# A change to a kernel

A Trainium2 kernel in raw Bass. Each change is traced through the code before it is run; then its result is given, and at the end why.

## The inputs

From the reference program:

~~~python
D_MODEL = 2048
BATCH = 1
SEQ = 256
DEPTH = 2
GRID_W = 64
CTX_LEN = 256
HEAD_DIM = 128
Q_BLOCK = 128
ROPE_BASE = 10000.0
EPS = 1e-6
NEG_INF = -1e30
A_HEADS = 8
A_QK_DIM = 64
A_V_DIM = 128
B_HEADS = 8
B_KV_HEADS = 2
WINDOW = 128
NBAND = (WINDOW + Q_BLOCK - 1) // Q_BLOCK
PAD = NBAND * Q_BLOCK
BAND = (2 * NBAND + 1) * Q_BLOCK
C_HEADS = 8
C_KV_HEADS = 2
D_HEADS = 8
D_Q_RANK = 512
D_KV_RANK = 256
D_NOPE = 128
D_ROPE = 64
D_V = 128
A_Q = A_HEADS * 2 * A_QK_DIM
A_K = A_HEADS * 2 * A_QK_DIM
A_V = A_HEADS * A_V_DIM
A_IN = A_Q + A_K + A_V
B_Q = B_HEADS * HEAD_DIM
B_K = B_KV_HEADS * HEAD_DIM
B_V = B_KV_HEADS * HEAD_DIM
B_IN = B_Q + B_K + B_V
C_Q = C_HEADS * HEAD_DIM
C_K = C_KV_HEADS * HEAD_DIM
C_V = C_KV_HEADS * HEAD_DIM
C_IN = C_Q + C_K + C_V
D_IN = D_Q_RANK + D_KV_RANK + D_ROPE
MIX_WIDTH = A_HEADS * A_V_DIM + B_HEADS * HEAD_DIM
EVEN_IN = A_IN + B_IN + MIX_WIDTH
ODD_IN = C_IN + D_IN + MIX_WIDTH
N_EVEN = (DEPTH + 1) // 2
N_ODD = DEPTH // 2
def setup_inputs(seed=0):
    out = dict(first_inputs(seed))
    for name, value in second_inputs(seed + 1).items():
        if name != "x":
            out[name + "_2"] = value
    return out
def setup_inputs(seed=0):
    import zlib
    import numpy as np
    out = dict(_drawn_inputs(seed))
    spreads = {}
    factors = {'b_mod': 5.052,
     'norm_g': 7.54,
     'a_lam_q1': 8.0,
     'a_lam_q2': 4.723,
     'a_lam_k2': 2.693,
     'a_sub_g': 8.0,
     'b_sink': 8.0,
     'c_q_g': 8.0,
     'c_k_g': 8.0,
     'd_q_a_g': 8.0,
     'd_kv_a_g': 8.0,
     'd_w_q_b': 3.287,
     'norm0_2': 4.109,
     'norm1_2': 5.623,
     'norm_f_2': 2.742}
    for name, (base, spread) in spreads.items():
        noise = np.random.default_rng([zlib.crc32(name.encode()), seed]).standard_normal(out[name].shape)
        drawn = base * np.exp(spread * noise) if base else spread * noise
        out[name] = __import__('jax').numpy.asarray(drawn.astype(out[name].dtype))
    for name, factor in factors.items():
        out[name] = (out[name] * factor).astype(out[name].dtype)
    return out
~~~

## The kernel

This version passes the check below. Parts that the changes do not touch are left out, as marked.

~~~python
import itertools
import math
from contextlib import ExitStack
import concourse.bass as bass
from concourse import mybir
import numpy as np
F32 = mybir.dt.float32
F32R = mybir.dt.float32r
ACT = mybir.ActivationFunctionType
ALU = mybir.AluOpType
AX = mybir.AxisListType
P = 128
DM = 2048
KT_ = DM // P
# ... lines 15 to 18 left out
BIG = 1e30
# ... lines 20 to 22 left out
GROUP = 2
RAW = 6
# ... lines 25 to 33 stand in the diff
    tok = np.arange(SEQ)
    def table(ang, copies):
        c, s = np.cos(ang).astype(f), np.sin(ang).astype(f)
        return (np.tile(np.concatenate([c, c], 1), (1, copies)),
                np.tile(np.concatenate([-s, s], 1), (1, copies)))
# ... lines 39 to 53 left out
    def two_rows(a):
        return np.concatenate([a[0:P, 0:P], a[P:2 * P, :]], 1)
    causal = two_rows(np.where(k <= q, 0, BIG))
# ... lines 57 to 76 stand in the diff
class Mixer:
    def __init__(self, heads, q, k, v, units, scale, rope, group, ycol, src, tq, tk):
        self.heads, self.q, self.k, self.v, self.units, self.scale = heads, q, k, v, units, scale
        self.rope, self.group, self.ycol, self.src, self.tq, self.tk = rope, group, ycol, src, tq, tk
# ... lines 81 to 84 left out
MIX = {
# ... lines 86 to 96 left out
class Chunk:
    def __init__(self, name, kind, w, c0, W, T, ks=None, lhs="h", dst=None, dcol=None, layer=0, ycol=None, block=None, row=None, scaled=None, flip=None, pieces=1):
        self.name, self.kind, self.w, self.c0, self.W, self.T = name, kind, w, c0, W, T
        self.ks = list(range(KT_)) if ks is None else ks
        self.lhs, self.dst, self.dcol, self.layer, self.ycol = lhs, dst, c0 if dcol is None else dcol, layer, ycol
        self.block, self.row, self.scaled = block, row, scaled
        self.flip, self.pieces = flip, pieces
        self.groups, self.end = [], {}
class Group:
    def __init__(self, n, ch, j, q0):
        self.n, self.ch, self.j, self.q0 = n, ch, j, q0
        self.ks = ch.ks[GROUP * j:GROUP * j + GROUP]
        self.quanta = 1 if ch.kind == "mod" else ch.T
        self.q1 = q0 + self.quanta
        self.split_at = 0
        self.macs = []
class Work:
    def __init__(self):
        self.groups, self.slots, self.chunks, self.sides, self.C, self.cut = [], [], [], [], {}, []
# ... lines 116 to 121 left out
        for n, g in enumerate(self.cut):
            g.s = n
            g.split_at = max(self.cut[n - SPLIT].q1 if n >= SPLIT else 0, self.groups[max(0, g.n - AHEAD)].q0 + 1)
            if self.C["a_q0"].q0 + 16 < g.q0 < self.C["y0_3"].q0:
# ... lines 126 to 132 stand in the diff
        for n, g in enumerate(self.loads):
            g.n = n
# ... lines 135 to 139 left out
    def put(self, ch, j):
        g = Group(len(self.groups), ch, j, len(self.slots))
        self.groups.append(g)
        if not ch.groups:
            self.chunks.append(ch)
            self.C[ch.name] = ch
            ch.q0 = g.q0
        ch.groups.append(g)
        for t in range(g.quanta):
            self.quantum(g, t)
    def quantum(self, g, t):
        self.slots.append((g, t))
        g.q1 = g.ch.q1 = len(self.slots)
        g.ch.end[t] = len(self.slots)
# ... lines 154 to 159 stand in the diff
        if slot < b0:
            return 1 + slot % 2
# ... lines 162 to 167 left out
        if slot < C["out0_3"].q1 - 7:
            p = (slot - C["y0_3"].q0) % 32
# ... lines 170 to 183 stand in the diff
            if late:
                slot, used = max(slot, self.sides[i - 1].macs_end + (9 if self.sides[i - 1].row is None else 1)), 0
            elif i and slot + 4 > taken_a:
                same = [p for p in self.sides[max(0, i - 2):i] if p.acc == (3 if i % 2 == 0 and slot > free_c else 2)]
                if same and same[-1].macs_end + 9 > slot:
                    slot, used = same[-1].macs_end + 9, 0
            for j in range(KT_ // GROUP):
# ... lines 191 to 193 left out
                for K, v in itertools.product(g.ks, ch.lanes):
                    while used >= self.room(slot):
                        slot, used = slot + 1, 0
# ... lines 197 to 203 left out
            elif ch.macs_end + 9 < taken_a:
                ch.acc = i % 2
            elif i % 2 == 0 and ch.mac0 > free_c and ch.macs_end + 9 < taken_c:
# ... lines 207 to 212 stand in the diff
            while self.loads[n].ch.kind in ("mod", "side") or self.loads[n].split_at <= g.q0 - LEAD:
                n += 1
# ... lines 215 to 228 left out
    def layers(self):
        def mod(name, l, n, kind="mod", **kw):
# ... lines 231 to 245 stand in the diff
        self.sides += [mod(f"gate1_{n}", 1, 8 + n, "side", row=n) for n in range(4)]
        self.run(b_q1)
# ... lines 248 to 259 left out
        c_q0, c_q1 = (Chunk(f"c_q{n}", "u", "o_w_in", 512 * n, 512, 2, dst="u1", layer=1) for n in range(2))
# ... lines 261 to 289 left out
        for n in range(4):
            ch = Chunk(f"out3_{n}", "res", "w_out1_2", 512 * n, 512, 2, lhs="y", layer=3)
# ... lines 292 to 302 stand in the diff
            i = i + ch.T if ch.T == 2 else 0
            if ch.kind in ("u", "gate"):
# ... lines 305 to 311 left out
        ch = self.C[name]
# ... lines 313 to 317 left out
        self.key = (m, n, u)
        self.X = f"X{i % 2}"
# ... lines 320 to 322 left out
        self.key = (m, n)
        self.units = []
class Plan:
# ... lines 326 to 329 left out
        self.W = W
# ... lines 331 to 338 left out
    def add(self, slot, name, *key):
        assert 0 <= slot < self.W.NS, (slot, name, key)
        self.at[slot].append((name, *key))
    def attend(self, m, score, lead, heads=None):
        M = MIX[m]
        slow = 1 if m in ("a", "f") else 0
        for n in range(M.heads) if heads is None else heads:
            new = n % M.group == 0
            kv = self.heads[-1].kv + (1 if new else 0) if self.heads else 0
            h = Head(len(self.heads), m, n, kv, new)
# ... lines 349 to 368 stand in the diff
                self.add(s0 - lead["front"], "front_q", m, n)
                self.add(s0 - lead["front"], "front_copy", "front_q", m, n)
# ... lines 371 to 397 left out
    def stick(self, h, s):
# ... lines 399 to 403 left out
        for o, name in ((0, "g_score"), (1, "g_soft"), (2, "g_log"), (5, "g_sum"), (6, "g_less"), (7, "g_exp"), (9, "g_pv"), (10, "g_finish")):
            self.add(s + o, name, h.n)
# ... lines 406 to 419 stand in the diff
                if ch.layer < 2:
                    add(max(ch.q0 + 1, C[f"out{ch.layer}_{int(ch.name[-1]) - 1}"].q1 + 3 if ch.name[-1] != "0" else 0), "gate", ch.name)
# ... lines 422 to 425 left out
        add(17, "root", "n0", 0)
        add(18, "x_scale", 0)
# ... lines 428 to 434 stand in the diff
        add(first, "tables", "b")
        self.attend("b", lambda n, u: first + 20 + 4 * (4 * n + u), lead)
# ... lines 437 to 445 left out
        for i, K in enumerate(last.ks):
# ... lines 447 to 449 left out
        q1, lat = C["out0_3"].q1, C["out0_3"].end[1]
# ... lines 451 to 480 left out
        q1 = C["out1_3"].q1
# ... lines 482 to 513 left out
        q1 = C["out2_3"].q1
# ... lines 515 to 528 left out
        q1 = C["out3_3"].q1
# ... lines 530 to 538 left out
                add(q1 + (3 if t else 1 if n == 3 else -1), "x_out", t, n)
    def beside(self):
# ... lines 541 to 547 stand in the diff
            if K == 0 and v == 0:
                add(slot - 3 if before is None else max(slot - 12, before + 3), "bias", ch.name)
                before = slot
        free = [s for s in range(W.NS) if not any(e[0] == "pv" for e in self.at[s])]
        for ch in W.sides:
# ... lines 553 to 569 left out
    def turns(self):
# ... lines 571 to 578 left out
        self.bank = {}
        def use(bank, *key):
            self.bank[key] = bank
            take(bank, *key)
        use("Y", "setup_c")
        for q, todo in enumerate(self.at):
            for e in todo:
# ... lines 586 to 598 left out
                elif name in ("cols", "fold", "fold_row"):
                    use("O", *e)
# ... lines 601 to 607 stand in the diff
                    use(("X0", "O")[key[2]] if key[0] == 0 else "pp3", *e)
                elif name in ("lat_turn", "kpe_turn", "fl_sum"):
# ... lines 610 to 616 left out
                elif name == "g_sum":
                    use("X1", *e)
                elif name == "g_pv":
# ... lines 620 to 626 stand in the diff
        self.stored, self.half_before = {}, {}
        last = [None, None, None]
        for ch in self.W.chunks:
# ... lines 630 to 637 left out
def build(nc, D, out):
    W = Work()
    C, groups, slots, NQ, NS = W.C, W.groups, W.slots, W.NQ, W.NS
# ... lines 641 to 646 left out
    exp_n, max_n, prob_n, a_n, scale_n, mod_n = {}, {}, {}, {}, {}, {}
    for x in sorted(plan.units, key=lambda x: nth.get(("exp", *x.key), 0)):
        if x.m in "befh":
            exp_n[x.key] = len(exp_n) + 1
        if x.m in "acd":
            max_n[x.key] = len(max_n) + 1
# ... lines 653 to 662 stand in the diff
        for e in todo:
            if e[0] == "mac":
# ... lines 665 to 669 left out
    for n, ch in enumerate(W.sides):
# ... lines 671 to 689 left out
    dram = {n: nc.dram_tensor(f"scratch_{n}", shape, F32, kind="Internal").ap() for n, shape in {
# ... lines 691 to 695 left out
    with ExitStack() as ctx:
        def sb(name, shape, dt=F32):
            return ctx.enter_context(nc.sbuf_tensor(name, shape, dt))
        def psum(name, shape):
            return ctx.enter_context(nc.psum_tensor(name, shape, F32))
        def sem(name):
            return ctx.enter_context(nc.semaphore(name))
# ... lines 703 to 706 left out
        w_hi = sb("w_hi", [P, SPLIT, GROUP * 512], F32R)
        w_lo = sb("w_lo", [P, SPLIT, GROUP * 512], F32R)
# ... lines 709 to 715 stand in the diff
        stat = sb("stat", [P, 240])
        arena = sb("arena", [P, 9728])
        pp = psum("pp", [P, 4, 512])
        pX = psum("pX", [P, 2, 512])
        pY = psum("pY", [P, 512])
        pO = psum("pO", [P, 512])
        bank = {**{f"pp{t}": pp[:, t, :] for t in range(4)}, "X0": pX[:, 0, :], "X1": pX[:, 1, :], "Y": pY[:, :], "O": pO[:, :]}
        ident, tri_ge, tri_le, ones_mat = (keep[:, c:c + P] for c in (C_ID, C_GE, C_LE, C_ONES))
# ... lines 724 to 726 left out
        freed = {b: sem(f"freed_{b}") for b in bank}
# ... lines 728 to 730 left out
        bias_here = sem("bias_here")
        scale_made = sem("scale_made")
        x_here, squared, meaned, rooted, diag_made, x_scaled = (sem(n) for n in ("x_here", "squared", "meaned", "rooted", "diag_made", "x_scaled"))
        x_again, cleared = [sem(f"x_again{n}") for n in range(4)], sem("cleared")
# ... lines 735 to 780 left out
        iw, ik2, ikT, relu, acc, work = at(7552, 2, 16), at(7584, 2, 128), at(7840, 256), at(8096, 2, 512), at(9120, 384), at(7584, 256)
# ... lines 782 to 788 left out
        SS = {"n0": (0, 4, 1), "n1": (4, 4, 4), "d": (20, 6, 1), "f1": (26, 2, 4), "n2": (34, 2, 4), "n3": (42, 2, 4), "f2": (50, 2, 4)}
        RS = {"n0": 0, "n1": 4, "d": 8, "f1": 14, "n2": 16, "n3": 18, "f2": 20}
# ... lines 791 to 798 left out
        half = {2: stat[:, 232:234], 3: stat[:, 234:236]}
        f2_before = stat[:, 236:238]
        per_tok = D["per_token"].rearrange("(t p) n -> p t n", p=P)
        def raw_of(g):
            return raw[:, g.slot, :] if g.slot < RAW else at(2048 + 1024 * (g.slot - RAW), 1024)
# ... lines 804 to 816 left out
        def freed_from(b, key):
            return freed[b], turn[b, key] + 1
# ... lines 819 to 823 left out
        def maced_all(ch, v=None):
# ... lines 825 to 827 left out
        class Own:
            def __init__(self, eng, s):
                self.eng, self.s, self.n = eng, s, 0
            def link(self, ins):
                ins.then_inc(self.s, 1)
                self.n += 1
                self.eng.wait_ge(self.s, self.n)
        stores = {}
        for ch in W.chunks:
            if ch.kind == "u":
                stores[ch.name] = plan.stored[ch.name]
        def chunk_for(m, n):
# ... lines 840 to 844 left out
                return f"kv_b{n // 2}"
            if m == "g":
# ... lines 847 to 853 stand in the diff
            n_kv[h.kv % 2] += 16 if h.new else 0
            n_k[h.kv % 2] += 0 if not h.new else 32 if h.m == "a" else 16
# ... lines 856 to 864 left out
        def fronts(copy, eng, which, m, n):
# ... lines 866 to 869 left out
            if which == "front_k":
                if h.kv >= 2:
                    eng.wait_ge(*score_done(plan.last_of_kv[h.kv - 2]))
                copy(KT[:, h.kv % 2, :], b, 1.0).then_inc(freed[name], 1)
# ... lines 874 to 901 left out
        block = ctx.enter_context(nc.Block())
        @block.sync
        def _(sp):
# ... lines 905 to 907 left out
            for g in W.loads:
# ... lines 909 to 920 left out
                src = weights[ch.w][g.ks[0] * P:(g.ks[0] + GROUP) * P, ch.c0:ch.c0 + ch.W]
                sp.dma_start(raw_of(g)[:, 0:GROUP * ch.W].rearrange("p (k n) -> p k n", n=ch.W),
                             src.rearrange("(k p) n -> p k n", p=P)).then_inc(raw_here[g.slot], 16)
# ... lines 924 to 931 left out
        def _(pool):
            def tokens(src, c, T, w=128):
                return src[0:T * P, c:c + w].rearrange("(t p) n -> p t n", p=P)
            def setup():
                gains = [(D["norm_g"][0:1], 0, 16), (D["norm_g"][1:2], 16, 16), (D["norm0_2"].rearrange("(a n) -> a n", a=1), 32, 16),
                         (D["norm1_2"].rearrange("(a n) -> a n", a=1), 48, 16), (D["d_q_a_g"][0:1], 64, 4), (D["d_kv_a_g"][0:1], 68, 2),
                         (D["final_g"].rearrange("(a n) -> a n", a=1), 70, 16)]
# ... lines 939 to 946 stand in the diff
                t = 2 * half + 1 if ch.T == 4 else 1
                h = ch.half[half]
                pool.wait_ge(*freed_from(ch.bank[t], ("acc", name, t)))
                if ch.flip:
                    dst = dram[ch.dst][ch.dcol + 256 * half:ch.dcol + 256 * half + 256, :].rearrange("(t p) n -> p t n", p=P)
                    src = ust[:, 2 * h:2 * h + 2, :]
                    pool.dma_start(dst[:, :, 0:512], src).then_inc(stored[h], 16)
                    w = P // (ch.pieces - 1)
                    for p in range(0, P, 2 * w):
                        pool.dma_start(dst[p:p + w, :, 512:768], src[p + w:p + 2 * w, :, 0:256]).then_inc(stored[h], 16)
                        pool.dma_start(dst[p + w:p + 2 * w, :, 512:768], src[p:p + w, :, 0:256]).then_inc(stored[h], 16)
                    return
                pool.dma_start(dram[ch.dst][256 * half:256 * half + 256, ch.dcol:ch.dcol + ch.W].rearrange("(t p) n -> p t n", p=P),
                               ust[:, 2 * h:2 * h + 2, 0:ch.W]).then_inc(stored[h], 16)
            def clear():
                pool.wait_ge(filled["O"], left["O", ("cols", mods[-1])])
                pool.memset(parts[:, :], 0.0).then_inc(parts_clear, 1)
# ... lines 964 to 976 left out
            def gate(name):
# ... lines 978 to 987 left out
                T = ch.T // 2
# ... lines 989 to 992 left out
            def tables(m):
# ... lines 994 to 998 left out
                def rope(dst, n):
# ... lines 1000 to 1126 left out
            def reload(n):
# ... lines 1128 to 1130 left out
                cols = slice(512 * n, 512 * n + 512)
# ... lines 1132 to 1183 left out
        def _(act):
            own = Own(act, own_act)
            def split(g):
# ... lines 1187 to 1190 left out
                act.activation(w_hi[:, g.s % SPLIT, 0:n], raw_of(g)[:, 0:n], ACT.Copy).then_inc(hi_done, 1)
            def setup():
                act.wait_ge(setup_here, 48)
# ... lines 1194 to 1200 stand in the diff
                    if half == 2:
                        act.wait_ge(gate_stored, 192)
                    return
                if p.kind == "u":
                    act.wait_ge(stored[half], stores[p.name][half])
                else:
                    act.wait_ge(gated, nth["gated", p.name, half])
            def evac(name, t):
# ... lines 1209 to 1211 left out
                act.wait_ge(quanta, ch.end[t])
                b = ch.bank[t]
                src, done = bank[b], freed[b]
                if ch.kind == "mod":
                    n = mod_n[name]
                    if n >= 1:
                        act.wait_ge(filled["O"], left["O", ("cols", mods[n - 1])])
                    act.activation(parts[0:BIAS0, :], src[0:BIAS0, :], ACT.Copy).then_inc(done, 1)
                    return
                if ch.kind == "lat":
                    s = t if name == "d_q" else 2 + t
                    n = 512 if name == "d_q" else 256
                    dst = latq[:, t, :] if name == "d_q" else latkv[:, t, :]
# ... lines 1225 to 1231 left out
                scale = 1.0
                if ch.kind == "gate":
                    scale = 0.5
                    if ch.layer == 2:
                        act.wait_ge(n2_scaled, 1)
                        scale = half[2][:, t:t + 1]
                    elif ch.layer == 3:
                        act.wait_ge(n3_halved, 1)
                        scale = half[3][:, t:t + 1]
                    act.activation(ust[:, 2 * h + t % 2, :], src, ACT.Tanh, scale=scale).then_inc(tanhed, 1)
                    return
                if ch.flip == "q":
                    scale = -MIX[name[0]].scale
                if ch.scaled in ("n2",):
                    act.wait_ge(n2_scaled, 1)
                    scale = rs12[:, t:t + 1]
                elif ch.scaled is not None:
                    k = {"dq": "d", "dkv": "d", "n3": "n3"}[ch.scaled]
                    act.wait_ge(rooted, nth["root", k, 0])
                    c = RS[k] + t + (2 if ch.scaled == "dkv" else 0)
                    scale = rs[:, c:c + 1]
                act.activation(ust[:, 2 * h + t % 2, 0:ch.W], src[:, 0:ch.W], ACT.Copy, scale=scale).then_inc(done, 1)
            def fold_row(name):
                ch = C[name]
                act.wait_ge(filled["O"], left["O", ("fold_row", name)])
                if ch.layer or ch.row:
                    act.wait_ge(gate_stored, 128 + 16 * ch.row if ch.layer else 32 * ch.row)
                for v in ch.lanes:
                    ins = act.activation(rows[32 * v:32 * v + 1, :], pO[32 * v:32 * v + 1, :], ACT.Copy)
                ins.then_inc(freed["O"], 1)
            def sq_x(t):
                act.wait_ge(x_here, 32)
                act.wait_ge(filled["X0"], left["X0", ("gains",)])
# ... lines 1265 to 1267 left out
            def x_scale(half):
                if half != 0:
                    return
                act.wait_ge(rooted, nth["root", "n0", 0])
                for t in (0, 1):
                    act.activation(xy[:, t, :], xy[:, t, :], ACT.Copy, scale=rs[:, RS["n0"] + t:RS["n0"] + t + 1]).then_inc(x_scaled, 1)
            def ctx_scale(t, n):
                act.wait_ge(rooted, nth["root", "n1", 1])
                x = xy[:, t, 1024 * n:1024 * n + 1024]
                act.activation(x, x, ACT.Copy, scale=rs[:, RS["n1"] + t:RS["n1"] + t + 1]).then_inc(x_scaled, 1)
            def sq(l, n, t):
                name = {0: "n1", 1: "f1", 2: "n3", 3: "f2"}[l]
                o, _, C4 = SS[name]
# ... lines 1281 to 1289 left out
            def x_turn(l, K, t0):
                key = ("x_turn", l, K, t0)
                b = bank_of[key]
                src = bank[b]
                act.wait_ge(filled[b], left[b, key])
                if l < 2:
                    i = nth[key] - 1
                    if l == 0:
                        act.wait_ge(scale_made, scale_n[f"scale0_{K // 4}"])
                        act.wait_ge(*freed_from("O", ("cols", f"shift0_{K // 4}")))
                        parts = [(K, 0, 0), (K, 256, 1)]
                    else:
                        act.wait_ge(scale_made, 8)
                        act.wait_ge(*freed_from("O", ("fold", "shift1_3", 1)))
                        parts = [(K, 0, t0 // 2), (K + 1, 256, t0 // 2)]
                    if i >= 4:
                        act.wait_ge(h_made, i - 3)
                    for k, o, v in parts:
                        ins = act.activation(TMP[:, i % 4, o:o + 256], src[:, o:o + 256], ACT.Identity,
                                             scale=Gc[:, 16 * l + k, v:v + 1], bias=mod_cols[:, 32 * l + k, v:v + 1])
# ... lines 1310 to 1433 left out
            def x_out_scaled(t, n):
# ... lines 1435 to 1437 left out
                act.activation(x, x, ACT.Copy, scale=rs[:, RS["f2"] + t:RS["f2"] + t + 1]).then_inc(out_act, 1)
# ... lines 1439 to 1443 left out
            ahead = 0
# ... lines 1445 to 1452 left out
        def _(dve):
            own = Own(dve, own_dve)
            def split(g):
                n = GROUP * g.ch.W
# ... lines 1457 to 1464 stand in the diff
                dve.wait_ge(freed["X0"], 1)
                own.link(dve.tensor_tensor(gain_cols[:, 32:48], gain_cols[:, 32:48], gain_cols[:, 70:86], ALU.mult))
            def evac(name, t):
                ch = C[name]
                b = ch.bank[t]
                if ch.kind == "gate":
# ... lines 1471 to 1473 left out
                    dve.scalar_tensor_tensor(z, z, 1.0, bank[b], ALU.add, ALU.mult).then_inc(freed[b], 1)
# ... lines 1475 to 1477 left out
                if ch.layer == 0:
                    dve.wait_ge(x_again[ch.c0 // 512], 32)
                dve.wait_ge(quanta, ch.end[t])
# ... lines 1481 to 1487 left out
            def gated_(name, half_):
# ... lines 1489 to 1494 left out
                for k in range(ch.ycol, ch.ycol + 512, 128):
                    for mm in m:
                        M = MIX[mm]
                        if M.ycol <= k < M.ycol + 128 * M.heads:
# ... lines 1499 to 1501 left out
                            elif mm == "g":
                                dve.wait_ge(*freed_from("O", ("g_pv", n)))
                            else:
                                dve.wait_ge(*freed_from("O", ("pv", mm, n, len(M.units) - 1)))
                if l < 2:
                    t0 = 2 * half_ if l == 0 else 2
                    y = xy[:, t0:t0 + 2, ch.ycol:ch.ycol + 512]
                    dve.scalar_tensor_tensor(y, y, 0.5, ust[:, 2 * half_:2 * half_ + 2, :], ALU.mult, ALU.mult).then_inc(gated, 1)
# ... lines 1510 to 1514 left out
            def scaled_gain(name, key):
                block = C[name].block
                if block % 32 >= 16:
                    dve.wait_ge(*freed_from("O", key))
                    k = 16 * (block // 32) + block % 16
# ... lines 1520 to 1530 stand in the diff
                dve.wait_ge(filled["O"], left["O", key])
                dve.tensor_reduce(mod_cols[:, block:block + 4, v], pO.rearrange("p (a n) -> p a n", n=128), AX.X, ALU.add).then_inc(freed["O"], 1)
                if v:
                    scaled_gain(name, key)
            def mac(name, K, v):
                ch = C[name]
                g = ch.groups[K // GROUP]
                acc, n = accs[C[name].acc][:, v, :], mac_n[name, K, v]
                if K % GROUP == 0 and v == 0:
                    dve.wait_ge(*raw_landed(g))
                if K == 0:
# ... lines 1542 to 1544 left out
                    elif ch.acc == 2:
                        dve.wait_ge(*freed_from(plan.U["b", 7, 3].X, ("score", "b", 7, 3)))
                    elif ch.acc == 3:
                        dve.wait_ge(roped, nth["rope", "a", 7])
                    elif ch.acc == 4:
                        dve.wait_ge(*folded(C["shift1_3"]))
# ... lines 1551 to 1557 stand in the diff
                    x = plan.U["a", n, 3]
                    dve.wait_ge(squares_made, nth["squares", *x.key])
                    dve.tensor_scalar(hms[:, n % 2, 0:4], hss[:, n % 2, 0:4], 1.0 / 128, EPS, ALU.mult, ALU.add).then_inc(meaned, 1)
                    return
                o, T, c = SS[name]
                r = RS[name]
                if name == "d":
                    dve.wait_ge(*freed_from("pp3", ("acc", "d_kv", 3)))
# ... lines 1566 to 1574 left out
                if c > 1:
                    own.link(dve.tensor_reduce(ms_[:, r + t0:r + t1], ss[:, o + c * t0:o + c * t1].rearrange("p (t c) -> p t c", c=c), AX.X, ALU.add))
                    src = ms_[:, r + t0:r + t1]
                else:
                    src = ss[:, o:o + T]
# ... lines 1580 to 1596 left out
            def x_turn(l, K, t0):
# ... lines 1598 to 1855 left out
                    dve.tensor_scalar(xy[:, t, c0:c0 + 128], pO[:, 0:128], rl[:, i, 0:1], None, ALU.mult).then_inc(freed["O"], 1)
# ... lines 1857 to 1873 left out
                dve.tensor_tensor(kpe_lo, pY[:, :].rearrange("p (k n) -> p k n", k=2), kpe_hi.bitcast(F32), ALU.subtract).then_inc(freed["Y"], 1)
# ... lines 1875 to 1935 left out
                dve.tensor_tensor(g_W, z, g_notb, ALU.add).then_inc(freed["X0"], 1)
# ... lines 1937 to 1939 left out
                dve.tensor_tensor(g_W, g_W, pX[:, 1, 0:384], ALU.subtract).then_inc(freed["X1"], 1)
            def g_finish(n):
                dve.wait_ge(filled["O"], left["O", ("g_pv", n)])
                dve.tensor_copy(xy[:, 2:4, 128 * n:128 * n + 128], pO[:, 0:256].rearrange("p (t n) -> p t n", t=2)).then_inc(freed["O"], 1)
# ... lines 1944 to 1955 left out
            ahead = 0
# ... lines 1957 to 1964 left out
        def _(pe):
            def begin(b, *key):
                if turn[b, key]:
                    pe.wait_ge(freed[b], turn[b, key])
                return bank[b]
            def setup():
                pe.wait_ge(setup_here, 48)
                pe.wait_ge(setup_silu, 1)
                pe.wait_ge(cleared, 2)
                pe.transpose(pY[:, 0:32], arena[0:32, 0:128], ident[0:32, 0:32]).then_inc(filled["Y"], 1)
            def gains():
                begin("X0", "gains")
                pe.wait_ge(gains_here, 16 * 7)
                pe.transpose(pX[:, 0, 0:86], arena[0:86, 128:256], ident[0:86, 0:86]).then_inc(filled["X0"], 1)
            def h_ready(ch, K):
# ... lines 1980 to 1990 left out
                if ch.layer == 1:
# ... lines 1992 to 1998 stand in the diff
                if ch.lhs == "kv_b":
                    return 4 + 2 * K + t // 2, 256 + 128 * (t % 2)
                return K, 128 * t
# ... lines 2002 to 2013 stand in the diff
                if ch.kind == "mod":
                    mod_quantum(g)
                    return
                s = g.s % SPLIT
                if t == 0:
                    pe.wait_ge(lo_done, g.s + 1)
                    if ch.kind != "mod" and ch.name in first_users:
                        for K in g.ks:
                            pe.wait_ge(*h_ready(ch, K))
                if g.j == 0:
                    begin(ch.bank[t], "acc", ch.name, t)
                hi = w_hi[:, s, 0:GROUP * ch.W].rearrange("p (k n) -> p k n", n=ch.W)
                lo = w_lo[:, s, 0:GROUP * ch.W].rearrange("p (k n) -> p k n", n=ch.W)
                for k, K in enumerate(g.ks):
                    a, z = g.j == 0 and k == 0, g is ch.groups[-1] and k == GROUP - 1
                    dst = bank[ch.bank[t]][:, 0:ch.W]
                    if ch.flip:
                        cols = slice(P * t, P * t + P)
                        pe.matmul(dst, hi[:, k, cols], hT_hi[:, K, :], start=a, stop=False)
                        pe.matmul(dst, hi[:, k, cols], hT_lo[:, K, :], start=False, stop=False)
                        ins = pe.matmul(dst, lo[:, k, cols], hT_hi[:, K, :], start=False, stop=z)
                        continue
                    kk, o = h_at(ch, K, t)
                    pe.matmul(dst, hT_hi[:, kk, o:o + P], hi[:, k, :], start=a, stop=False)
                    pe.matmul(dst, hT_hi[:, kk, o:o + P], lo[:, k, :], start=False, stop=False)
                    ins = pe.matmul(dst, hT_lo[:, kk, o:o + P], hi[:, k, :], start=False, stop=z)
# ... lines 2040 to 2052 stand in the diff
                pe.wait_ge(*maced_all(C[name], v))
                for k in range(4):
# ... lines 2055 to 2062 left out
            def x_turn(l, K, t0):
# ... lines 2064 to 2291 left out
    arrays, D = {}, {}
# ... lines 2293 to 2296 left out
        D[name] = nc.dram_tensor(f"in_{name}_dram", a.shape, _mybir.dt.from_np(a.dtype), kind="ExternalInput").ap()
# ... lines 2298 to 2301 left out
~~~

## The check

Each version is built for the chip and then run in the instruction-level simulator with its race detector on. The run must end, and the outputs must be finite and agree with the reference within bounds. A version can fail by a data race, a semaphore race, a deadlock, NaN or inf, wrong values, a read of memory that it has not written, or a refusal by the build. The simulator fills memory that was never written with NaN and refuses most reads of bytes that still belong to an earlier tile.

## Change 1, to the kernel above

~~~diff
--- before.py
+++ after.py
@@ -25,9 +25,9 @@
 MORE = 7
 SPLIT = 4
 AHEAD = 3
-EARLY = 3
+EARLY = 5
 LEAD = 3
-NMOD, BIAS0 = 24, 98
+NMOD, BIAS0 = 12, 100
 EVEN1, ODD1, EVEN2, ODD2 = 6656, 4416, 6992, 8200
 def shape_constants():
     f = np.float32
@@ -57,20 +57,13 @@
     dilated = two_rows(np.where(weight > 0, 0, BIG))
     i, j = np.arange(P)[:, None], np.arange(P)[None, :]
     before = np.concatenate([i < tok[None, :], i < np.arange(P)[None, :]], 1)
-    sel = np.zeros((P, 2 * NMOD + 256), f)
-    for b in (0, 32, 64, 96):
-        for v in range(2):
-            sel[b + v, v:2 * NMOD:2] = 1
-            sel[b + v, 2 * NMOD + 128 * v:2 * NMOD + 128 * v + 128] = 1
-    for n in range(NMOD):
-        sel[BIAS0 + n, 2 * n:2 * n + 2] = 1
     turned = [t.T for r in (ropes[0:2], ropes[2:4]) for t in r]
-    per_part = np.concatenate([i == j, i >= j, i <= j, i >= 0 * j, sel, before, np.where(before, 0, -BIG),
+    per_part = np.concatenate([i == j, i >= j, i <= j, i >= 0 * j, before, np.where(before, 0, -BIG),
                                causal, dilated, two_rows(weight), *turned], 1).astype(f)
     return per_token, per_part
 ROPE_A64, ROPE_A128, ROPE_P128, ROPE_P64 = range(4)
 BAND = 1024
-C_ID, C_GE, C_LE, C_ONES, C_SEL, C_ROW, C_BEFORE = 0, 128, 256, 384, 512, 512 + 2 * NMOD, 768 + 2 * NMOD
+C_ID, C_GE, C_LE, C_ONES, C_BEFORE = 0, 128, 256, 384, 512
 C_NOTBEFORE, C_CAUSAL, C_DILATED, C_WEIGHT = (C_BEFORE + 384 * n for n in range(1, 5))
 C_ROPE_T = C_WEIGHT + 384
 C_KEEP = C_BEFORE
@@ -126,7 +119,7 @@
                 g.split_at += 1
         self.loads = []
         for g in self.groups:
-            self.loads.insert(max(0, len(self.loads) - (EARLY if g.ch.name == "b_q0" else 0)), g)
+            self.loads.insert(max(0, len(self.loads) - (EARLY if g.ch.name in ("b_q0", "b_q1a") and g.j < 6 else 0)), g)
         self.beside()
         last, uses = {}, {}
         first = next(n for n, g in enumerate(self.loads) if g.ch.name == "b_q1")
@@ -154,6 +147,34 @@
     def run(self, ch, upto=None):
         for j in range(len(ch.ks) // GROUP if upto is None else upto):
             self.put(ch, j)
+    def startup(self, scale0, shift0, *beside):
+        pending, queue = [], []
+        def begin(j):
+            for ch in beside:
+                g = Group(len(self.groups), ch, j, len(self.slots))
+                self.groups.append(g)
+                if not ch.groups:
+                    self.chunks.append(ch)
+                    self.C[ch.name] = ch
+                    ch.q0 = g.q0
+                ch.groups.append(g)
+                pending.extend((g, t) for t in range(ch.T))
+        def some(n):
+            for _ in range(n):
+                if queue and not pending:
+                    begin(queue.pop(0))
+                if pending:
+                    self.quantum(*pending.pop(0))
+        for n in range(4):
+            for i in range(8):
+                for j in (2 * i % 8, 2 * i % 8 + 1):
+                    self.put((scale0, shift0)[i // 4][n], j)
+                if n and i == 2:
+                    queue += [2 * n - 2, 2 * n - 1]
+                some((1, 2)[i % 2])
+        queue += [6, 7]
+        while queue or pending:
+            some(1)
     def room(self, slot):
         C = self.C
         b0, a0 = C["a_q0"].q0 + 4, C["a_q0"].q0 + 148
@@ -170,14 +191,12 @@
             return 4 < p < 29 and 1 + (p % 5 in (1, 3))
         if slot < C["c_q0"].q0 + 4:
             return 0
-        if C["c_kv"].q0 + 6 <= slot < C["c_kv"].q1:
-            return 1
         return (slot - C["c_kv"].q1) % 4 in (0, 1)
     def beside(self):
         C = self.C
         free_b, free_c, taken_a, taken_c = C["a_q0"].q0 + 152, C["y0_0"].q0 + 92, C["y0_0"].q0 + 20, C["c_q0"].q0 + 40
         self.macs = []
-        slot, used = C["b_q1"].q0 + 4, 0
+        slot, used = C["shift0_3"].q1 + 9, 0
         for i, ch in enumerate(self.sides):
             late = ch.name.startswith("gate1")
             ch.lanes = (0,) if late else (0, 1)
@@ -207,6 +226,7 @@
                 ch.acc = 3
             else:
                 ch.acc = 2
+                print(ch.name, ch.mac0, ch.macs_end, free_b, taken_a, free_c, taken_c)
                 assert ch.mac0 > free_b
         n = 0
         for g in self.sided:
@@ -231,15 +251,10 @@
             return Chunk(name, kind, f"w_mod{l}", 512 * n, 512, 1, layer=l, **kw)
         shift0 = [mod(f"shift0_{n}", 0, n, block=4 * n) for n in range(4)]
         scale0 = [mod(f"scale0_{n}", 0, 4 + n, block=16 + 4 * n) for n in range(4)]
-        b_q0, b_q1 = (Chunk(n, "u", "e_w_in", c, 512, 4, flip="q", dst="b_q", dcol=c - 3072, pieces=3) for n, c in (("b_q0", 3072), ("b_q1", 3584)))
+        b_q0, b_q1a, b_q1 = (Chunk(n, "u", "e_w_in", c, w, w // 128, flip="q", dst="b_q", dcol=c - 3072, pieces=3)
+                             for n, c, w in (("b_q0", 3072, 512), ("b_q1a", 3584, 256), ("b_q1", 3840, 256)))
         b_kv = Chunk("b_kv", "u", "e_w_in", 4096, 512, 4, dst="u0")
-        for n in range(4):
-            for m, ch in enumerate((scale0[n], shift0[n])):
-                self.run(ch)
-                if n:
-                    self.put(b_q0, 2 * n - 2 + m)
-        for j in (6, 7):
-            self.put(b_q0, j)
+        self.startup(scale0, shift0, b_q1a, b_q0)
         turned = list(range(8, 16)) + list(range(0, 8))
         self.sides = [mod(f"gate0_{n}", 0, 8 + n, "side", row=n) for n in range(4)]
         self.sides += [mod(f"{k}1_{n}", 1, o + n, "side", block=32 + 4 * (o + n)) for n in range(4) for k, o in (("scale", 4), ("shift", 0))]
@@ -292,11 +307,13 @@
             self.run(ch, upto=5 if n == 3 else None)
         self.tokens_first(ch, (5, 6, 7))
     def banks(self):
-        i = half = third = n = 0
+        i = half = third = 0
         for ch in self.chunks:
             if ch.kind == "mod":
-                ch.bank = [("Y", "X1")[n % 2]]
-                n += 1
+                ch.bank = ["Y"]
+                continue
+            if ch.name == "b_q1a":
+                ch.bank, ch.half = ["X0", "X1"], [1]
                 continue
             ch.bank = [f"pp{t}" if ch.T == 4 else f"pp{(i + t) % 3}" for t in range(ch.T)]
             ch.bank = {"c_q1": ["pp0", "pp3"], "d_q": ["pp1", "pp2"]}.get(ch.name, ch.bank)
@@ -349,20 +366,19 @@
             self.heads.append(h)
             self.H[m, n] = h
             s0 = score(n, 0)
-            ahead = 2 if (m, n) == ("c", 0) else 0
-            self.add(s0 - lead["load"] - (4 if ahead else 7 if (m, n) == ("c", 1) else 0), "load", m, n)
+            self.add(s0 - lead["load"], "load", m, n)
             if m == "c" and new:
                 for o, name in ((18, "load"), (15, "ssq"), (14, "root"), (12, "rope")):
                     self.add(s0 - o - (6 if n else 0), name, "ck", n)
             if m == "c":
-                self.add(s0 - lead["ssq"] - ahead, "ssq", m, n)
-                self.add(s0 - lead["ssq"] + 1 - ahead, "root", "c", n)
+                self.add(s0 - lead["ssq"], "ssq", m, n)
+                self.add(s0 - lead["ssq"] + 1, "root", "c", n)
             if M.rope is not None:
-                self.add(s0 - lead["rope"] - ahead, "rope", m, n)
+                self.add(s0 - lead["rope"], "rope", m, n)
             if m == "h":
                 self.add(s0 - 1, "h_bias", n)
             if m in QUAD and m != "a" and new:
-                s = s0 - {("b", 0): 3, ("b", 4): 4, ("c", 0): 6, ("c", 4): 10}.get((m, n), lead["front"] + 1)
+                s = s0 - {("b", 0): 3, ("b", 4): 4, ("c", 0): 8, ("c", 4): 10}.get((m, n), lead["front"] + 1)
                 self.add(s, "front_k", m, n)
                 self.add(s, "front_copy", "front_k", m, n)
             if m not in FLIPPED:
@@ -406,14 +422,14 @@
         h.done = s + 10
     def schedule(self):
         C, add = self.W.C, self.add
-        early = [f"scale0_{n}" for n in range(4)]
         for ch in self.W.chunks:
             for t in range(ch.T):
-                add(ch.end[t], "evac", ch.name, t)
+                if ch.kind != "mod" or ch.name.startswith("shift"):
+                    add(ch.end[t], "evac", ch.name, t)
                 if ch.kind == "u" and t % 2:
                     add(ch.end[t] + 1, "store", ch.name, t // 2)
-            if ch.kind == "mod":
-                add(ch.q1 + (7 if ch.name in early else 1 if ch.name == "shift0_3" else 3), "cols", ch.name)
+            if ch.kind == "mod" and ch.name.startswith("shift"):
+                add(ch.q1 + (1 if ch.name == "shift0_3" else 2), "cols", ch.name)
             if ch.kind == "res":
                 for t in range(ch.T):
                     add(ch.end[t] + 1, "sq", ch.layer, int(ch.name[-1]), t)
@@ -428,7 +444,7 @@
         add(18, "x_scale", 1)
         for n in range(4):
             for k in range(4):
-                add(C[f"shift0_{n}"].q1 + (3 + k if n < 3 else 1 + k // 2), "x_turn", 0, 4 * n + k, 0)
+                add(C[f"shift0_{n}"].q1 + ((4, 6, 7, 9) if n == 0 else (4, 5, 7, 8) if n < 3 else (2, 2, 4, 5))[k], "x_turn", 0, 4 * n + k, 0)
         first = C["a_q0"].q0
         second = C["y0_0"].q0
         lead = {"load": 11, "rope": 7, "front": 4}
@@ -541,7 +557,7 @@
         W, add = self.W, self.add
         for ch in W.sides:
             W.C[ch.name] = ch
-        add(W.C["b_q1"].q0 - 6, "clear")
+        add(W.C["shift0_3"].q1 + 3, "clear")
         before = None
         for slot, ch, K, v in W.macs:
             add(slot, "mac", ch.name, K, v)
@@ -601,7 +617,7 @@
                 elif name == "x_turn":
                     l, K, t = key
                     if l == 0:
-                        use(("X0", "O")[K % 2], *e)
+                        use("Y" if K in (12, 14) else "O", *e)
                     else:
                         use(("X0", "O")[K // 2 % 2] if l == 1 else ("X1", "Y")[K // 2 % 2], *e)
                 elif name == "y_turn":
@@ -620,7 +636,7 @@
                     use("O", *e)
             if q < self.W.NQ:
                 g, t = self.W.slots[q]
-                if g.j == 0:
+                if g.j == 0 and not (g.ch.kind == "mod" and g.ch.name.startswith("shift")):
                     take(g.ch.bank[t], "acc", g.ch.name, t, fills=False)
     def stores(self):
         n = [0, 0, 0]
@@ -653,10 +669,9 @@
         if x.m in "af":
             prob_n[x.key] = len(prob_n) + 1
     for ch in W.chunks:
-        if ch.kind == "mod":
+        if ch.kind == "mod" and ch.name.startswith("shift"):
             mod_n[ch.name] = len(mod_n)
-            if ch.block % 32 >= 16:
-                scale_n[ch.name] = len(scale_n) + 1
+            scale_n[ch.name.replace("shift", "scale")] = len(scale_n) + 1
     mods = list(mod_n)
     mac_n, mac_end = {}, {}
     for todo in plan.at:
@@ -709,7 +724,7 @@
         ust = sb("ust", [P, 6, 512])
         parts, rows = ust[:, 4, :], ust[:, 5, :]
         keep = sb("keep", [P, C_KEEP])
-        cT = sb("cT", [P, KT_, 2])
+        cT = sb("cT", [P, KT_, 6])
         mod_cols = sb("mod_cols", [P, 64, 2])
         gain_cols = sb("gain_cols", [P, 86])
         Gc = sb("Gc", [P, 32, 2])
@@ -847,7 +862,7 @@
                 return "g2" if n < 4 else "g5"
             if m == "f":
                 return f"f{(1536 + 128 * n + 127) // 512}"
-            return {"c": "c_kv" if n < 4 else "c_q1", "e": "e2", "h": "h4" if n == 0 else "h5"}[m]
+            return {"c": "c_kv", "e": "e2", "h": "h4" if n == 0 else "h5"}[m]
         q_count, kv_count, k_count, n_q, n_kv, n_k = {}, {}, {}, [0, 0], [0, 0], [0, 0]
         for h in plan.heads:
             n_q[h.qi % 2] += 32 if h.m in "dba" else 16
@@ -939,8 +954,7 @@
                 for a, r, n in gains:
                     pool.dma_start(arena[r:r + n, 128:256], a.rearrange("a (k p) -> (a k) p", p=P)).then_inc(gains_here, 16)
                 pool.memset(half_neg, -0.5).then_inc(setup_done, 1)
-                for l in range(2):
-                    pool.dma_start(parts[BIAS0 + 12 * l:BIAS0 + 12 * l + 12, :], D["b_mod"][l].rearrange("(c n) -> c n", n=512)).then_inc(bias_here, 16)
+                pool.dma_start(parts[BIAS0:BIAS0 + NMOD, :], D["b_mod"][0].rearrange("(c n) -> c n", n=512)).then_inc(bias_here, 16)
                 pool.wait_ge(setup_done, 1)
             def store(name, half):
                 ch = C[name]
@@ -1194,7 +1208,8 @@
                 own.link(act.activation(arena[0:32, 0:128], arena[0:32, 0:128], ACT.Silu))
                 act.nop().then_inc(setup_silu, 1)
                 act.wait_ge(filled["Y"], left["Y", ("setup_c",)])
-                act.activation(cT[:, :, :], pY[:, 0:32].rearrange("p (v k) -> p k v", v=2), ACT.Copy).then_inc(freed["Y"], 1)
+                act.wait_ge(cleared, 2)
+                act.activation(cT[:, :, 2:4], pY[:, 0:32].rearrange("p (v k) -> p k v", v=2), ACT.Copy).then_inc(freed["Y"], 1)
             def half_free(ch, half):
                 p = plan.half_before[ch.name, half]
                 if p is None:
@@ -1457,8 +1472,8 @@
                 dve.wait_ge(hi_done, g.s + 1)
                 dve.tensor_tensor(w_lo[:, g.s % SPLIT, 0:n], raw_of(g)[:, 0:n], w_hi[:, g.s % SPLIT, 0:n].bitcast(F32), ALU.subtract).then_inc(lo_done, 1)
             def setup():
-                for b in ("Y", "X1"):
-                    dve.memset(bank[b], 0.0).then_inc(cleared, 1)
+                dve.memset(bank["Y"], 0.0).then_inc(cleared, 1)
+                dve.memset(cT[:, :, :], 0.0).then_inc(cleared, 1)
             def gains():
                 dve.wait_ge(filled["X0"], left["X0", ("gains",)])
                 dve.tensor_copy(gain_cols[:, :], pX[:, 0, 0:86]).then_inc(freed["X0"], 1)
@@ -1520,11 +1535,17 @@
                     g = gain_cols[:, k:k + 4].unsqueeze(2).broadcast_to([P, 4, 2])
                     dve.scalar_tensor_tensor(Gc[:, k:k + 4, :], mod_cols[:, block:block + 4, :], 1.0, g, ALU.add, ALU.mult).then_inc(scale_made, 1)
             def cols(name):
-                block = C[name].block
                 key = ("cols", name)
                 dve.wait_ge(filled["O"], left["O", key])
-                dve.tensor_copy(mod_cols[:, block:block + 4, :], pO[:, 0:8].rearrange("p (a b) -> p a b", b=2)).then_inc(freed["O"], 1)
-                scaled_gain(name, key)
+                row_groups = pO.rearrange("p (a r n) -> p a n r", a=4, r=4)
+                for v0, one in ((2, name), (0, name.replace("shift", "scale"))):
+                    own.link(dve.tensor_reduce(mod_cols[:, C[one].block:C[one].block + 4, :], row_groups[:, :, v0:v0 + 2, :], AX.X, ALU.add))
+                for one in (name, name.replace("shift", "scale")):
+                    m = BIAS0 + C[one].c0 // 512
+                    block = mod_cols[:, C[one].block:C[one].block + 4, :]
+                    ins = dve.tensor_tensor(block, block, pO.rearrange("p (a n) -> p a n", a=4)[:, :, m:m + 1].broadcast_to([P, 4, 2]), ALU.add)
+                ins.then_inc(freed["O"], 1)
+                scaled_gain(name.replace("shift", "scale"), key)
             def fold(name, v):
                 block = C[name].block
                 key = ("fold", name, v)
@@ -1551,7 +1572,7 @@
                 else:
                     dve.wait_ge(maced, mac_n[name, K - 1, v])
                 k = K % GROUP
-                dve.scalar_tensor_tensor(acc, raw_of(g)[:, 512 * k:512 * k + 512], cT[:, K, v:v + 1], parts[:, :] if K == 0 else acc,
+                dve.scalar_tensor_tensor(acc, raw_of(g)[:, 512 * k:512 * k + 512], cT[:, K, 2 + v:3 + v], parts[:, :] if K == 0 else acc,
                                          ALU.mult, ALU.add).then_inc(maced, 1)
             def sums(name, n):
                 if name == "a":
@@ -1992,7 +2013,7 @@
                     return h_made, nth["x_turn", 1, pair, 0 if ch.T == 2 else 2]
                 return given(("x_turn", ch.layer, pair, 0))
             last_ks = C["y0_3"].ks
-            first_users = {"b_q0", "out0_0", "c_q0", "c_kv", "q_b0", "kv_b0", "out1_0", "idx0", "out2_0", "g0", "out3_0"}
+            first_users = {"b_q1a", "out0_0", "c_q0", "c_kv", "q_b0", "kv_b0", "out1_0", "idx0", "out2_0", "g0", "out3_0"}
             def h_at(ch, K, t):
                 if ch.lhs in ("q_b", "y"):
                     return K, 256 + 128 * t
@@ -2002,12 +2023,14 @@
             def mod_quantum(g):
                 ch = g.ch
                 pe.wait_ge(*raw_landed(g))
-                if g.j == 0:
+                shift = ch.name.startswith("shift")
+                if g.j == 0 and not shift:
                     begin(ch.bank[0], "acc", ch.name, 0)
                 b = bank[ch.bank[0]]
                 for k, K in enumerate(g.ks):
                     r = 32 * (K % 4)
-                    ins = pe.matmul(b[r:r + 2, :], cT[:, K, :], raw_of(g)[:, 512 * k:512 * k + 512], start=K < 4, stop=K >= 12)
+                    ins = pe.matmul(b[r:r + 4, :], cT[:, K, 0:4] if shift else cT[:, K, 2:6], raw_of(g)[:, 512 * k:512 * k + 512],
+                                    start=K < 4 and not shift, stop=K >= 12 and shift)
                 ins.then_inc(quanta, 1)
             def quantum(g, t):
                 ch = g.ch
@@ -2040,13 +2063,11 @@
                 ins.then_inc(quanta, 1)
             def cols(name):
                 b = begin("O", "cols", name)
-                n = mod_n[name]
-                pe.wait_ge(*freed_from(C[name].bank[0], ("acc", name, 0)))
-                pe.wait_ge(bias_here, 32)
-                m = 12 * C[name].layer + C[name].c0 // 512
-                p, pick = parts[0:BIAS0 + NMOD, :], keep[0:BIAS0 + NMOD, C_SEL + 2 * m:C_SEL + 2 * m + 2]
+                pe.wait_ge(*freed_from("Y", ("acc", name.replace("shift", "scale"), 0)))
+                pe.wait_ge(bias_here, 16)
+                r = BIAS0 + NMOD
                 for k in range(4):
-                    ins = pe.matmul(b[:, 2 * k:2 * k + 2], p[:, 128 * k:128 * k + 128], pick, start=True, stop=True)
+                    ins = pe.transpose(b[:, 128 * k:128 * k + r], parts[0:r, 128 * k:128 * k + 128], ident[0:r, 0:r])
                 ins.then_inc(filled["O"], 1)
             def fold(name, v):
                 b = begin("O", "fold", name, v)
~~~

### Trace

**Step 1. Hunks in order.**
- Constants: `EARLY` 5, `NMOD, BIAS0 = 12, 100`. The `sel` table and `C_SEL`, `C_ROW` go, so `keep` is narrower.
- Loads: `b_q0` and `b_q1a` groups with `g.j < 6` load 5 places early.
- New `startup` interleaves scale0, shift0, `b_q1a` and `b_q0`. `room` loses a case. `beside` starts at `shift0_3.q1 + 9`. A print is added.
- `b_q1` is cut into `b_q1a` (256 wide, X0/X1, half 1) and `b_q1` (256). Mod chunks all use Y.
- Layer-1 head `c` timings are reset. Evac and cols run for shift chunks only. `x_turn` slots move and use O, or Y for K 12 and 14. `clear` moves.
- Y's "acc" turn is taken by scale only. `mod_n` and `scale_n` are rebuilt.
- `cT` becomes `[P, 16, 6]`. `chunk_for("c", n)` is always `c_kv`. The bias DMA is single. Setup memsets Y and `cT`.
- `cols` uses transposes and reductions. `mac` reads `cT` 2+v. `first_users` names `b_q1a`.

**Step 2. Does `cT` hold what each matmul expects?** DVE writes zeros over all six columns, the second `cleared` increment. ACT does `act.wait_ge(cleared, 2)`, then fills columns 2:4. PE's first scale quantum does `begin("Y", "acc", "scale0_0", 0)`. `setup_c` took turn 0, so it waits for `freed["Y"]` 1, which ACT posts on that copy. The zeros and the values both precede the matmul. Slice 2:6 is (c0, c1, 0, 0) and slice 0:4 is (0, 0, c0, c1). The `mac` slice `2 + v:3 + v` gives c_v.

**Step 3. Accumulation in Y.** K=0 writes rows 0..3, K=1 rows 32..35, K=3 rows 96..99, each with start for scale. The Trainium skill's PSUM page says a start clears bits per bank and per 32-partition quadrant, so these four starts do not disturb each other. K=4 adds to rows 0..3. Shift K=0 has `start=K < 4 and not shift`, False, so it adds zero to rows 0,1 and its values to rows 2,3. Scale's K=0 matmul has already set those bits. Shift K=15 stops rows 96..99. Scale ends in rows 32q+0,1 and shift in 32q+2,3.

**Step 4. Are the other rows finite?** Y was memset whole. The setup transpose leaves values in columns 0:32 of all rows. ACT copies `src[0:100, :]` to `parts`; rows 100..111 come from the bias DMA, 16 on `bias_here`. Every row of `parts[0:112]` is written and finite when PE transposes it.

**Step 5. `cols` arithmetic.** The transpose leaves row i of part k at O column 128k+i. `"p (a r n) -> p a n r"` has n=32; `v0:v0+2` picks rows 32r+v0 and +1 and reduces over r. v0=2 goes to shift, v0=0 to scale, matching step 3. The leftover values of step 4 sit at n >= 4 and are not selected. The bias column is 100+n for shift and 104+n for scale, below 112. Columns 112..127 of each part are unwritten, and r=3 reads only 96..99. The reductions are linked through `own` before the in-place adds. Each add has one PSUM input. `ins.then_inc(freed["O"], 1)` sits on the last add, and `scaled_gain` waits for it.

**Step 6. Turns on Y.** Takes: setup_c 0, scale0_0 1, scale0_1 2, scale0_2 3, scale0_3 4, then x_turn 12 and 14. Frees: the ACT copy, then one evac per shift. PE's `cols` waits for the scale turn + 1, which is that evac. For scale0_1 the begin waits 2, met by shift0_0's evac. ACT guards `parts` by `filled["O"]` of the previous cols. This balances.

**Step 7. Startup slots by hand.** n=0 takes slots 0..15, so shift0_0.q1=16. Its x_turns are at 20, 22, 23, 25. `b_q1a` j=0 starts after six groups of n=1, at slot 22, and needs K 0,1 from slots 20 and 22; `turns` walks a slot's entries before its quantum. j=0 fills 22, 25, 26, 29, 32, 33, and j=1 begins at 36. shift0_1.q1=39, x_turns 43..47, j=2 at 50. shift0_2.q1=67, turns 71..75, j=4 at 78. shift0_3.q1=95, cols 96, turns 97, 97, 99, 100. j=6 is at 100 and j=7 at 106. No group precedes its turns.

**Step 8. Splits and w_hi.** `b_q1a` j=0 is group 22, so split_at is groups[19].q0+1=20, before 22. Reuse of a ring place waits for `cut[n - SPLIT].q1`. `quantum` updates q1, and groups do not overlap beyond their j, so order holds. The load positions by `EARLY` keep b_q order. Raw slot assignment is left out.

**Step 9. `b_q1a` banks and staging.** X0 has served `gains` (freed by DVE); X1 is fresh and the first matmul has start. Half 1 means ust 2:4. The store waits X1's evac and writes b_q rows 512..767; `b_q1` writes 768..1023. `b_q0`'s upper half uses the predecessor wait in `half_free`. The half assignment of `b_q1` (T=2) and the store waits for heads 4..7 of `b` are left out. `gated_` reads `ust[:, 2 * half_:...]`, so it needs the halves of layer 0's `gate` chunks to be [0, 1]; the printed lines do not settle that.

**Step 10. `clear` and macs.** `clear` is at 98, waits for the last cols' `filled["O"]`, then zeroes `parts`. The first bias is at 101 and the first mac at 104. Extra raw places begin at arena 2048 and end at 9216. Where `accs` lie is left out, so overlap cannot be shown. The assertion on `free_b` concerns chunks ending past `taken_a`; an earlier start of the sides does not point at it.

**Step 11. Head `c` loads.** Heads 4..7 read columns of `c_q1`, but now wait for `c_kv`'s store. If `c_q1` is stored after `c_kv` and nothing else orders it, the load races in DRAM: the DMA page says only a completion semaphore orders such a pair. The order of these chunks and the wait are left out. Four heads of attention lie between, and later chunks that reuse the staging halves wait on those stores. This stays open.

**Step 12. Removed names.** `C_SEL` was used in the old `cols`, which is rewritten; no printed line uses `C_ROW`. `mod_n` is now read only for shift names. `cT` grows 256 bytes per partition, while `keep` shrinks by 1216.

**Step 13. Weighing.** The new start-up is consistent in rows, flags, turns, slots and bias. The riskiest access is the shift matmul accumulating on scale's rows, closed by `start=K < 4 and not shift` after scale's start. The doubt left is step 11, a possible DRAM race, and then the halves of step 9. No printed line proves either, so a pass is forecast with moderate confidence.

Verdict before the run: it passes the check (chance of passing: 60 in 100).

### Result

The version was refused by the build.

~~~text
AssertionError: matmul output free dimension mismatch: expected 512 (rhs free dimension), but got 256
  line 2320, in kernel: build(nc, D, out)
  line 1985, in build: @block.tensor
  line 2303, in _: quantum(*slots[q])
  line 2055, in quantum: pe.matmul(dst, hi[:, k, cols], hT_hi[:, K, :], start=a, stop=False)
~~~

## Trying a fix

The message refuses `pe.matmul(dst, hi[:, k, cols], hT_hi[:, K, :], start=a, stop=False)`: the moving operand has 512 columns and the output 256. In the flipped branch the weights are stationary, 128 columns per `t`, and all 512 columns of `hT_hi[:, K, :]` stream, so `ch.W` counts weight columns and not output columns. Yet `dst` is cut to `0:ch.W`. The two agreed while `b_q0` and `b_q1` were 512 wide; the line that creates `b_q1a` and `b_q1` with widths of 256 and `flip="q"` parts them. The ACT evacuation has the same slip: it would copy 256 columns, while `store` sends 512 from `ust`. Both places need 512 columns for flipped chunks. Widening the chunks instead would undo the cut of `b_q1`.

~~~diff
--- before.py
+++ after.py
@@ -1266,5 +1266,6 @@
                     c = RS[k] + t + (2 if ch.scaled == "dkv" else 0)
                     scale = rs[:, c:c + 1]
-                act.activation(ust[:, 2 * h + t % 2, 0:ch.W], src[:, 0:ch.W], ACT.Copy, scale=scale).then_inc(done, 1)
+                width = 512 if ch.flip else ch.W
+                act.activation(ust[:, 2 * h + t % 2, 0:width], src[:, 0:width], ACT.Copy, scale=scale).then_inc(done, 1)
             def fold_row(name):
                 ch = C[name]
@@ -2050,5 +2051,5 @@
                 for k, K in enumerate(g.ks):
                     a, z = g.j == 0 and k == 0, g is ch.groups[-1] and k == GROUP - 1
-                    dst = bank[ch.bank[t]][:, 0:ch.W]
+                    dst = bank[ch.bank[t]][:, 0:512 if ch.flip else ch.W]
                     if ch.flip:
                         cols = slice(P * t, P * t + P)
~~~

The output now matches the 512 streamed columns and fills one bank, and the evacuation fills all the columns that `store` reads. No count or allocation changes; unflipped chunks keep `ch.W`. The build stopped in the tensor block, so nothing had yet been simulated. Still open are the store waits of heads 4 to 7 of `c`, which now name only `c_kv`, the staging half of `b_q1`, and left-out counts on `bias_here`. These keep the odds near even. Chance of passing: 50 in 100.

The patched version deadlocked.

~~~text
DeadlockException: Deadlock detected!
simulate(): machine quiescent with 7 timeline(s) still parked — deadlock:
  Core 0: ACT waits for PL, PL waits for ACT.
  Core 0: ACT is stuck at I-4347 (EventSemaphore, just before kernel.py:1269): gate_stored (Sem151) is 176 and must be >= 192. PL I-2058 (DMACopy, kernel.py:990) would add 16, but comes 4 instructions after I-2050, where PL is stuck.
  Core 0: PL is stuck at I-2050 (DMACopy, kernel.py:973): freed_pp2 (Sem126) is 20 and must be >= 21. ACT I-4358 (Activation, kernel.py:1269) would add 1, but comes 7 instructions after I-4347, where ACT is stuck; 36 more instructions would add to it.
[cut]
~~~

### A second try, on top of the first

The run shows that the first fault is gone; it hid this deadlock. ACT, in `evac`, holds at `act.wait_ge(gate_stored, 192)` for a chunk in half 2, with 176 posted: 128 from gate0 and three of the four rows of gate1. The last 16 comes from a Pool DMA queued behind a `store` that waits for `freed_pp2` 21, which ACT posts only later. So the fourth row's store is placed too late. The line deleted from `room` gave gate1's macs every slot from `c_kv.q0 + 6` to `c_kv.q1`; the remaining rule gives two in four. Restoring it brings the row forward without touching the start-up. Likely the next fault: heads 4 to 7 of `c` read columns of `c_q1` but wait for `c_kv`; that wait is restored too. The message is cut.

~~~diff
--- before.py
+++ after.py
@@ -192,4 +192,6 @@
         if slot < C["c_q0"].q0 + 4:
             return 0
+        if C["c_kv"].q0 + 6 <= slot < C["c_kv"].q1:
+            return 1
         return (slot - C["c_kv"].q1) % 4 in (0, 1)
     def beside(self):
@@ -863,5 +865,5 @@
             if m == "f":
                 return f"f{(1536 + 128 * n + 127) // 512}"
-            return {"c": "c_kv", "e": "e2", "h": "h4" if n == 0 else "h5"}[m]
+            return {"c": "c_kv" if n < 4 else "c_q1", "e": "e2", "h": "h4" if n == 0 else "h5"}[m]
         q_count, kv_count, k_count, n_q, n_kv, n_k = {}, {}, {}, [0, 0], [0, 0], [0, 0]
         for h in plan.heads:
~~~

The macs of gate1 return to their former rate, so the fourth row's store should again precede the first store from half 2 in Pool's order. The sides start about four slots later than before, relative to `a_q0`, which may eat some of that margin. The half taken by the 256-wide `b_q1` could also have moved half 2 to an earlier chunk, and later phases of the run are still unseen. Those doubts leave the odds a little above even. Chance of passing: 52 in 100.

The patched version passed the check.

The patched version passed, though it was not run on a chip. The run confirms both widths and that the deadlock is gone; the two restored parts were not tested apart. The patch cures the faults and gives up two parts of the change: the lower rate in `room` and the wait on `c_kv` alone. The latter guesses at a left-out order of chunks, so a race there is not proven.

## Why change 1 failed

Outside FP8 DoubleRow, a matmul's output has as many free columns as its moving operand. The message states it, and the Trainium skill's TensorE page agrees with `lhsT.T @ rhs`. Before the change, `b_q0` and `b_q1` had W equal to the token width, so `0:ch.W` happened to be right.

The second fault follows from queue order: Pool takes its instructions in program order, so a wait that holds ACT must not depend on a Pool instruction queued behind one whose own wait only a later instruction of ACT can meet. The rate in `room` sets when gate1's macs end, and so where its rows can fall in that order. The lines that place the rows' stores are left out, so this link is inferred from the restored rate and the run that passed.

On a chip. The build refuses this version, so no program exists and nothing reaches a chip.

The trace in hindsight. Step 9 stopped short. It visited `b_q1a`'s banks and staging and settled for "X1 is fresh and the first matmul has start", assuming that a chunk of half the width fits the flip path. The flipped `store`, with `dst[:, :, 0:512]`, shows that a flipped result is 512 wide whatever W is; set beside `src[:, 0:ch.W]` in `evac` and `bank[ch.bank[t]][:, 0:ch.W]` in `quantum`, it would have exposed both slices. Step 13 then called the start-up consistent.

Step 1 noted that `room` loses a case, but step 10 followed only the start of the macs. Its "earlier start of the sides" is also wrong: `b_q1.q0 + 4` was slot 100 before the change, and `shift0_3.q1 + 9` is slot 104. It did not carry the later end of gate1 to `act.wait_ge(gate_stored, 192)`, the wait that deadlocked. The slot counts of step 7 recount correctly.

Step 11's doubt about heads 4 to 7 of `c` stays open: the patched version restores the wait on `c_q1`, and no run reported a race there.

To carry over. When a chunk's width changes, write out the stationary, moving and output shapes for each matmul form that uses it. Where operands are swapped, as under `flip`, check that the output, the evacuation and the store all follow the moving operand's width. When a rate in a schedule changes, follow the delayed work to each wait that counts it, and check the queue order there.
